# A change to a kernel

A Trainium2 kernel in raw Bass. Each change is traced through the code before it is run; then its result is given, and at the end why.

## The inputs

From the reference program:

~~~python
D_MODEL = 1024
BATCH = 1
SEQ = 256
DEPTH = 1
NSA_WIDTH = D_MODEL // 2
POOL_WIDTH = D_MODEL // 4
SGU_WIDTH = D_MODEL // 4
MIX_WIDTH = NSA_WIDTH + POOL_WIDTH + SGU_WIDTH
NSA_HEADS = 8
NSA_KV_GROUPS = 2
HEADS_PER_GROUP = NSA_HEADS // NSA_KV_GROUPS
HEAD_DIM = NSA_WIDTH // NSA_HEADS
KV_WIDTH = NSA_KV_GROUPS * HEAD_DIM
GATE_WIDTH = NSA_HEADS * 3
CMP_STRIDE = 16
CMP_LEN = 2 * CMP_STRIDE
CMP_HIDDEN = 2 * HEAD_DIM
SEL_BLOCK = 64
SEL_TOPK = 16
N_LOCAL_SEL = 2
SEL_RATIO = SEL_BLOCK // CMP_STRIDE
SEL_AGG = (1.0, 2.0, 2.0, 2.0, 1.0)
FORCE_SCORE = 1e9
WINDOW = 512
Q_BLOCK = 128
REL_BUCKETS = 32
REL_MAX_DIST = 1024
POOL_WINDOWS = (2, 4, 8, 16)
POOL_GROUPS = len(POOL_WINDOWS)
POOL_CH = POOL_WIDTH // POOL_GROUPS
SGU_GROUPS = 4
SGU_CH = SGU_WIDTH // SGU_GROUPS
SGU_CHUNK = 128
IN_WIDTHS = (NSA_WIDTH, KV_WIDTH, KV_WIDTH, KV_WIDTH, KV_WIDTH, KV_WIDTH, KV_WIDTH,
             GATE_WIDTH, POOL_WIDTH, SGU_WIDTH, SGU_WIDTH)
MEM_LEN = 256
def setup_inputs(seed=0):
    out = dict(first_inputs(seed))
    for name, value in second_inputs(seed + 1).items():
        if name != "x":
            out[name + "_2"] = value
    return out
def setup_inputs(seed=0):
    import zlib
    import numpy as np
    out = dict(_drawn_inputs(seed))
    spreads = {}
    factors = {'cmp_b1': 8.0,
     'cmp_b2': 8.0,
     'sgu_norm_b': 8.0,
     'conv_b': 6.864,
     'mlstm_head_norm_w_2': 7.432}
    for name, (base, spread) in spreads.items():
        noise = np.random.default_rng([zlib.crc32(name.encode()), seed]).standard_normal(out[name].shape)
        drawn = base * np.exp(spread * noise) if base else spread * noise
        out[name] = __import__('jax').numpy.asarray(drawn.astype(out[name].dtype))
    for name, factor in factors.items():
        out[name] = (out[name] * factor).astype(out[name].dtype)
    return out
~~~

## The kernel

This version passes the check below. Parts that the changes do not touch are left out, as marked.

~~~python
from contextlib import ExitStack
import concourse.bass as bass
from concourse import mybir
F32 = mybir.dt.float32
F32R = mybir.dt.float32r
ALU = mybir.AluOpType
ACT = mybir.ActivationFunctionType
AX = mybir.AxisListType
P = 128
S = 256
META = 16
T = META + S
D = 1024
KT = D // P
HEADS, GROUPS, HD = 8, 2, 64
NCMP = 15
CSTRIDE = 16
CMP_FIRST = P // CSTRIDE - 1
FFN_TILES = 22
E_TILES = 16
GELU_HEAD = 1
MEM_HEADS = 4
LHEADS = 4
EPS = 1e-6
MASKED = -1.0e30
SLOTS = 4
AHEAD = SLOTS - 1
_LAYOUT = [("kc", 1), ("vc", 1), ("vsw", 2), ("ks", 1), ("kw", 1), ("cmp", 4), ("q", 4), ("gates", 1), ("sgu_v", 2), ("sgu_u", 2),
           ("pool", 2), ("mk", 8), ("sgu_mix", 0), ("pool_mix", 0), ("w_out", 8), ("mv", 4), ("mq", 8), ("mv2", 4),
           ("mo", 8), ("up", 44), ("down", 24), ("conv_in", 64), ("conv_out", 16), ("lgates", 1), ("lk", 8),
           ("lq", 8), ("lv", 16), ("oz", 32), ("lout", 16)]
CHUNK = {}
NCHUNKS = 0
# ... lines 34 to 40 stand in the diff
    TILE[_name] = _t
    _t += _TILES.get(_name, _n)
_COLS = [("g_mix_pre", 8), ("g_mix_post", 8), ("g_mem_pre", 8), ("g_mem_kv", 8), ("g_mem_post", 8),
         ("g_ffn_pre", 8), ("g_ffn_post", 8), ("g_conv", 8), ("g_mlstm", 8), ("g_final", 8),
         ("pool_scale", 2), ("cmp_b1", 2), ("cmp_b2k", 1), ("cmp_b2v", 64), ("cmp_pos", 32), ("cmp_w2", 128),
         ("sgu_g", 256), ("sgu_b", 256), ("sgu_bias", 256), ("sgu_w", 512), ("pool_w", 128), ("pool_inv", 512),
# ... lines 47 to 53 left out
NORM_X, NORM_MEM, NORM_MIX, NORM_X1, NORM_MEMOUT, NORM_X2, NORM_FFN, NORM_H0, NORM_H1, NORM_FINAL = range(10)
PRE_X, PRE_H1 = range(2)
RAW_X1, RAW_X2, RAW_H0, RAW_H1 = range(4)
ACT_MEM = 4
ACT_FFN = ACT_MEM + MEM_HEADS
ACT_CONV = ACT_FFN + FFN_TILES
ACT_LSTM = ACT_CONV + E_TILES
SQ_H1, SQ_FINAL = 32, 40
# ... lines 62 to 64 left out
def span(k, w):
    return slice(k * w, (k + 1) * w) if isinstance(k, int) else bass.ds(k * w, w)
class Chain:
    def __init__(self, eng, sem):
        self.eng, self.sem, self.count = eng, sem, 0
# ... lines 70 to 75 left out
    def note(self, ins):
        ins.then_inc(self.sem, 1)
        self.count += 1
        return ins
    def wait(self):
        self.eng.wait_ge(self.sem, self.count + self.earlier)
# ... lines 82 to 88 stand in the diff
        def sem(name):
            return ctx.enter_context(nc.semaphore(name))
        def psum(name, cols):
            return ctx.enter_context(nc.psum_tensor(name, [P, cols], F32))
        raw = sb("raw", [P, SLOTS, D])
        w_hi = sb("w_hi", [P, SLOTS, D], F32R)
        w_lo = sb("w_lo", [P, SLOTS, D], F32R)
        XR = sb("XR", [P, KT, T])
# ... lines 97 to 100 left out
        AH = sb("AH", [P, E_TILES * T], F32R)
        AL = sb("AL", [P, E_TILES * T], F32R)
        cst = sb("cst", [P, NCOLS])
        ident = sb("ident", [P, P])
# ... lines 105 to 108 left out
        SQ = sb("SQ", [P, KT, T])
        root = sb("root", [P, T])
        rstd = sb("rstd", [P, T])
# ... lines 112 to 115 left out
        small = sb("small", [P, 160])
        AR = sb("AR", [P, 12200])
        def col(name, i=0, w=1):
            return cst[:, COL[name] + i:COL[name] + i + w]
        def ar(off, *dims):
            n = 1
            for d in dims:
                n *= d
            v = AR[:, off:off + n]
            if len(dims) == 1:
                return v
            if len(dims) == 2:
                return v.rearrange("p (a b) -> p a b", a=dims[0])
            if len(dims) == 3:
                return v.rearrange("p (a b c) -> p a b c", a=dims[0], b=dims[1])
            return v.rearrange("p (a b c d) -> p a b c d", a=dims[0], b=dims[1], c=dims[2])
        bias = ar(0, HEADS, S)
# ... lines 133 to 155 left out
        stats = ar(11520, 2, 6)
        mv = ar(11532, 2, 2)
        rs2 = ar(11536, 2)
        mx4 = ar(11540, 4)
        sm4 = ar(11544, 4)
        rc4 = ar(11548, 4)
# ... lines 162 to 167 stand in the diff
        vn = sqv[:, 1024:1536].rearrange("p (a b) -> p a b", a=2)
        yv = Y[:, :, :].rearrange("p a b -> p (a b)")
        pT = yv[:, 0:544].rearrange("p (a b) -> p a b", a=2)
        wA = yv[:, 544:1088].rearrange("p (a b) -> p a b", a=2)
        wB = yv[:, 1088:1632].rearrange("p (a b) -> p a b", a=2)
        pd = yv[:, 1632:2144].rearrange("p (a b) -> p a b", a=2)
# ... lines 174 to 214 left out
        SC = psum("scores", 1024)
# ... lines 216 to 222 left out
        bias_stored, bias_loaded, out_stored = sem("bias_stored"), sem("bias_loaded"), sem("out_stored")
        weights_loaded = [sem(f"weights_loaded{s}") for s in range(SLOTS)]
        hi_ready, lo_ready, chunk_done = sem("hi_ready"), sem("lo_ready"), sem("chunk_done")
        evacuated = [sem("evacuated0"), sem("evacuated1")]
        consts_ready = sem("consts_ready")
        sgu_masked = sem("sgu_masked")
        sq_ready, stat_ready, root_ready = sem("sq_ready"), sem("stat_ready"), sem("root_ready")
# ... lines 230 to 232 left out
        normed, normed_hi, normed_lo = sem("normed"), sem("normed_hi"), sem("normed_lo")
# ... lines 234 to 236 left out
        act_ready, act_hi, act_lo = sem("act_ready"), sem("act_hi"), sem("act_lo")
# ... lines 238 to 251 left out
            sem("m_scores"), sem("m_max"), sem("m_exped"), sem("m_probs"), sem("m_turned"), sem("m_copied"), sem("m_outs"))
        f_init, f_gelu = sem("f_init"), sem("f_gelu")
        c_sig = sem("c_sig")
        g_raw, g_ln, g_rows, g_turned, g_cols = (
            sem("g_raw"), sem("g_ln"), sem("g_rows"), sem("g_turned"), sem("g_cols"))
        l_vturned, l_vcopied = sem("l_vturned"), sem("l_vcopied")
        l_scores, l_rows, l_decay, l_masked, l_probs, l_num, l_hn, l_sq, l_stat, l_root = (
# ... lines 259 to 264 stand in the diff
        def wait_evacuated(eng, t, i=0):
            eng.wait_ge(evacuated[t % 2], t // 2 + 1 + 2 * i)
        def wait_chunk(eng, n, i=0):
            eng.wait_ge(chunk_done, n + 1 + 4 * i)
        def freed(ins, t):
            ins.then_inc(evacuated[t % 2], 1)
        def wait_y(eng, update):
            eng.wait_ge(y_ready, 7 * update + 7)
            wait_evacuated(eng, TILE[("w_out", "mo", "down")[update]] + KT - 1)
        def a_hi(k, w=S):
            return AH[:, span(k, w)]
        def a_lo(k, w=S):
            return AL[:, span(k, w)]
        def wait_rstd(eng, e):
            eng.wait_ge(rstd_ready, max(e, 1))
        def raw_parts(lo):
            return (lambda k: XH[:, k, lo:T]), (lambda k: XL[:, k, lo:T])
        def l_in(part, lo):
            return lambda k: part[:, (8 + k) * T + lo:(9 + k) * T]
        def l_out(part, k):
            if k < 8:
                return (XH if part is AH else XL)[:, k, 0:S]
            return (MH if part is AH else ML)[:, k - 8, :]
# ... lines 288 to 293 left out
        def _(sp):
            sp.dma_start(rb[0:32, :], rel_bias).then_inc(rel_loaded, 16)
            sp.dma_start(hot[0:33, :], onehot).then_inc(rel_loaded, 16)
            for c in range(2):
                sp.dma_start(XR[:, 4 * c:4 * c + 4, META:T], x_in[:, 4 * c:4 * c + 4, :]).then_inc(x_loaded[c], 16)
            sp.dma_start(cst[:, 0:GAINS], params[:, 0:GAINS]).then_inc(gains_loaded, 16)
            def load(n, i=0):
                if n >= SLOTS:
                    sp.wait_ge(lo_ready, n - SLOTS + 1 + 4 * i)
                sp.dma_start(raw[:, n % SLOTS, :], weights[n + 4 * i]).then_inc(weights_loaded[n % SLOTS], 16)
# ... lines 304 to 306 left out
            sp.dma_start(mem_raw, mem_in).then_inc(mem_loaded, 16)
            sp.dma_start(cst[:, GAINS:NCOLS], params[:, GAINS:NCOLS]).then_inc(params_loaded, 16)
            load(3)
            sp.dma_start(XR[:, :, 0:META], meta_in).then_inc(meta_loaded, 16)
            rounds = (NCHUNKS - SLOTS) // SLOTS
            with sp.Fori(0, rounds) as i:
                for s in range(SLOTS):
# ... lines 314 to 323 stand in the diff
            def sum_squares(ready, lo):
                ready(0)
                for m in range(1, KT - 1):
                    ready(m)
                    ins = nc.gpsimd.tensor_tensor(SS[:, lo:T], SQ[:, 0, lo:T] if m == 1 else SS[:, lo:T], SQ[:, m, lo:T], ALU.add)
                    if m < KT - 2:
                        chain.link(ins)
                ins.then_inc(sum_ready, 1)
            def sum_pairs(count, lo):
                for k in range(0, KT, 2):
                    pool.wait_ge(sq_ready, 8 * count + k + 2)
                    nc.gpsimd.tensor_tensor(SQ[:, k, lo:T], SQ[:, k, lo:T], SQ[:, k + 1, lo:T], ALU.add).then_inc(pair_summed, 1)
            def rest(pre, lo, h, l):
                for k in range(1, KT, 2):
                    pool.wait_ge(normed_hi, 8 * pre + k + 1)
                    nc.gpsimd.tensor_tensor(l(k), SQ[:, k, lo:T], h(k).bitcast(F32), ALU.subtract).then_inc(rest_pool, 1)
            nc.gpsimd.memset(ones_d[:, :], 1.0 / D).then_inc(consts_ready, 1)
            nc.gpsimd.memset(ones_h[:, :], 1.0 / 512).then_inc(consts_ready, 1)
            nc.gpsimd.memset(ones_1[:, :], 1.0).then_inc(consts_ready, 1)
            chain.link(nc.gpsimd.memset(ident[:, :], 0.0))
# ... lines 344 to 346 left out
            nc.gpsimd.affine_select(out=sel[:, :, :], in_=sel[:, :, :], compare_op=ALU.not_equal, fill=1.0, base=0,
                                    pattern=[[-1, LHEADS], [0, P]], channel_multiplier=1).then_inc(consts_ready, 1)
# ... lines 349 to 353 left out
            for half in (4, 2, 1):
                ins = nc.gpsimd.tensor_tensor(KTm[:, 0:half, :], KTm[:, 0:half, :], KTm[:, half:2 * half, :], ALU.add)
# ... lines 356 to 369 left out
            pool.dma_start(bias_rows, vec[0:HEADS, :]).then_inc(bias_stored, 16)
# ... lines 371 to 388 left out
            for update, name in enumerate(("w_out", "mo", "down")):
                if name == "down":
                    def ffn_pool(p, i, hidden, rest):
# ... lines 392 to 395 left out
                        nc.gpsimd.tensor_tensor(rest, Ft[:, p % 2, :], hidden.bitcast(F32), ALU.subtract).then_inc(act_lo, 1)
# ... lines 397 to 401 left out
                sum_squares(lambda m: wait_evacuated(pool, TILE[name] + m), META)
                wait_rstd(pool, (NORM_MIX, NORM_MEMOUT, NORM_FFN)[update])
                wait_y(pool, update)
                for k in (POOL_FROM, POOL_FROM + 1):
                    chain.link(nc.gpsimd.tensor_tensor(Y[:, k, META:T], Y[:, k, META:T], rstd[:, META:T], ALU.mult))
                    nc.gpsimd.tensor_tensor(XR[:, k, META:T], XR[:, k, META:T], Y[:, k, META:T], ALU.add).then_inc(x_updated_pool, 1)
                sum_pairs(update + 1, 0 if name == "down" else META)
            with pool.Fori(0, E_TILES) as i:
                pool.wait_ge(c_conv, i + 1)
                nc.gpsimd.tensor_tensor(Yc, Yc, rstd[:, :], ALU.mult).then_inc(c_scaled, 1)
            sum_squares(lambda m: pool.wait_ge(sq_ready, SQ_H1 + m + 1), 0)
            rest(PRE_H1, 0, l_in(AH, 0), l_in(AL, 0))
# ... lines 414 to 416 left out
                                        pattern=[[1, S]], channel_multiplier=-1).then_inc(l_masked, 1)
                nc.gpsimd.affine_select(out=Dl[:, S:S + P], in_=Dl[:, S:S + P], compare_op=ALU.is_ge, fill=0.0,
                                        base=0, pattern=[[1, P]], channel_multiplier=-1).then_inc(l_masked, 1)
            l_mask(0)
            for h in range(LHEADS):
                if h + 1 < LHEADS:
# ... lines 423 to 429 stand in the diff
            def hi(n, i=0):
                act.wait_ge(weights_loaded[n % SLOTS], 16 * (n // SLOTS + 1) + 16 * i)
                if n >= SLOTS:
                    act.wait_ge(chunk_done, n - SLOTS + 1 + 4 * i)
                nc.scalar.activation(w_hi[:, n % SLOTS, :], raw[:, n % SLOTS, :], ACT.Copy).then_inc(hi_ready, 1)
            def ahead(n, i=0):
                if n + AHEAD < NCHUNKS:
                    hi(n + AHEAD, i)
            def load_root():
                nc.scalar.activation(small[:, 157:158], eps_col, ACT.Sqrt)
            def take_root(e, w, lo, dst=root, loaded=False):
                if not loaded:
                    load_root()
                act.wait_ge(stat_ready, e + 1)
                nc.scalar.activation(dst[:, lo:T], OB[1][:, 0:w], ACT.Sqrt, bias=eps_col).then_inc(root_ready, 1)
            def to_hi(pre, lo, dst, k):
                act.wait_ge(normed, 8 * pre + k + 1)
                nc.scalar.activation(dst(k), SQ[:, k, lo:T], ACT.Copy).then_inc(normed_hi, 1)
# ... lines 448 to 452 left out
            def raw_to_hi(lo, u, gain):
                dst = raw_parts(lo)[0]
                for k in range(KT):
                    wait_x(u, k)
                    nc.scalar.activation(dst(k), XR[:, k, lo:T], ACT.Copy, scale=col(gain, k)).then_inc(raw_hi, 1)
            def square_x(lo, update):
                for k in range(0, KT, 2):
                    wait_x(update, k + 1)
                    nc.scalar.activation(SQ[:, k:k + 2, lo:T], XR[:, k:k + 2, lo:T], ACT.Square).then_inc(sq_ready, 2)
            def to_y(t, m, gain, n):
                if m == KT // 2:
                    load_root()
                if m == KT - 1:
                    wait_chunk(act, n)
                    nc.scalar.activation(SQ[:, m, META:T], acc(t)[:, 0:S], ACT.Square).then_inc(last_sq, 1)
                    freed(nc.scalar.activation(Y[:, m, META:T], acc(t)[:, 0:S], ACT.Copy, scale=col(gain, m)), t)
                else:
                    wait_chunk(act, n)
                    nc.scalar.activation(Y[:, m, META:T], acc(t)[:, 0:S], ACT.Copy, scale=col(gain, m)).then_inc(y_ready, 1)
# ... lines 472 to 475 left out
            for k in range(0, KT, 2):
                if k % 4 == 0:
                    act.wait_ge(x_loaded[k // 4], 16)
                nc.scalar.activation(SQ[:, k:k + 2, META:T], XR[:, k:k + 2, META:T], ACT.Square).then_inc(sq_ready, 2)
# ... lines 480 to 487 left out
            nc.scalar.activation(vec[0:HEADS, :], OB[0][0:HEADS, :], ACT.Copy).then_inc(bias_copied, 1)
            n, t = CHUNK["kc"], TILE["kc"]
            wait_chunk(act, n)
            for g in range(GROUPS):
                src = acc(t)[g * HD:(g + 1) * HD, 0:S]
# ... lines 493 to 496 left out
            chain.wait()
# ... lines 498 to 500 left out
            nc.scalar.activation(KTm[:, :, :], mem_raw, ACT.Square).then_inc(mem_sq, 1)
# ... lines 502 to 506 left out
            nc.scalar.activation(root_m[:, 0:S], PTB[:, 0:S], ACT.Sqrt, bias=eps_col).then_inc(root_ready, 1)
            for c in range(4):
                ahead(CHUNK["cmp"] + c)
            for j in range(4):
# ... lines 511 to 514 left out
                if j == 0:
                    act.wait_ge(cmp_hidden, 1)
                    nc.scalar.activation(hk, OB[1][:, 0:32], ACT.Gelu_apprx_tanh, bias=col("cmp_b1", 0)).then_inc(cmp_copied, 1)
                    act.wait_ge(hc_zero, 1)
                    for r in range(4):
                        nc.scalar.activation(hc[:, :, r, 0:NCMP], OB[0][:, 0:32].rearrange("p (g c) -> p g c", g=2)[:, :, 0:NCMP],
                                             ACT.Gelu_apprx_tanh, bias=col("cmp_b1", 1)).then_inc(cmp_copied, 1)
# ... lines 522 to 526 left out
            def out_hi(j):
                act.wait_ge(outs, j + 1)
                nc.scalar.activation(a_hi(j), OB[j % 2][:, 0:S], ACT.Copy).then_inc(act_hi, 1)
            def fill_act(h):
                if h == 0:
                    t = TILE["sgu_v"]
                    wait_chunk(act, CHUNK["sgu_v"] + 1)
                    freed(nc.scalar.activation(vg[:, :, :], acc(t)[:, :].rearrange("p (a b) -> p a b", a=2), ACT.Copy), t)
                    act.wait_ge(cp_turned, 1)
                    nc.scalar.activation(PcT[:, :, :], OB[0][:, 0:512].rearrange("p (g t) -> p g t", g=2),
                                         ACT.Copy).then_inc(cp_copied, 1)
                if h == GELU_HEAD:
# ... lines 539 to 542 left out
                    wait_evacuated(act, TILE["sgu_v"])
                    nc.scalar.activation(vg[:, :, :], vg[:, :, :], ACT.Gelu_apprx_tanh).then_inc(sgu_gelu, 1)
                if h == 2:
# ... lines 546 to 551 left out
                    nc.scalar.activation(rs2, mv[:, :, 1], ACT.Sqrt, bias=eps_col).then_inc(sgu_root, 1)
            for h in range(HEADS):
# ... lines 554 to 557 left out
                for b in range(4):
                    lo, w = (P * b, P) if b < 2 else (S * (b - 1), S)
                    last = nc.scalar.activation(Sx[:, lo:lo + w], Sx[:, lo:lo + w], ACT.Exp, bias=mx4[:, b:b + 1],
                                                accum_out=sm4[:, b:b + 1])
                    if b < 3:
                        chain.note(last)
                chain.wait()
# ... lines 565 to 578 left out
                if h == 0:
                    act.wait_ge(mem_normed, 1)
                    nc.scalar.activation(MH[:, :, :], mem_raw, ACT.Copy).then_inc(mem_hi, 1)
                act.wait_ge(turned, h + 1)
                nc.scalar.activation(PTx[:, :, :], PTB[:, :].rearrange("p (b t) -> p b t", b=2)[:, :, 0:384],
                                     ACT.Copy).then_inc(copied, 1)
                fill_act(h)
            for j in range(2):
                wait_evacuated(act, TILE["pool_mix"])
                wait_evacuated(act, TILE["pool_mix"] + 1)
                nc.scalar.activation(a_hi(4 + j), t512[:, j * S:(j + 1) * S], ACT.Copy).then_inc(mix_hi, 1)
            for j in range(2):
                act.wait_ge(sgu_gated, 1)
                nc.scalar.activation(a_hi(6 + j), vg[:, j, :], ACT.Copy).then_inc(mix_hi, 1)
# ... lines 593 to 613 left out
            def m_exp(h):
# ... lines 615 to 617 left out
                for b in range(2):
                    last = nc.scalar.activation(Em[:, h % 2, b, :], SC[:, (h % 2) * 512 + b * S:(h % 2) * 512 + (b + 1) * S],
                                                ACT.Exp, bias=small[:, 16 + 2 * h + b:17 + 2 * h + b],
                                                accum_out=small[:, 24 + 2 * h + b:25 + 2 * h + b])
# ... lines 622 to 624 left out
            def m_copy(h):
# ... lines 626 to 628 left out
                nc.scalar.activation(PTm[:, h % 2, :, :], PTB[:, (h % 2) * 512:(h % 2) * 512 + 512].rearrange("p (m t) -> p m t", m=2),
                                     ACT.Copy).then_inc(m_copied, 1)
            def m_hi(h):
                act.wait_ge(m_outs, h + 1)
                nc.scalar.activation(AH[:, 2 * h * S:(2 * h + 2) * S], OB[h % 2][:, :], ACT.Copy).then_inc(act_hi, 1)
# ... lines 634 to 663 left out
            def ffn_act(p, i, hidden):
                for v in range(2):
# ... lines 666 to 668 left out
                    nc.scalar.activation((Gt, Vt)[v][:, p % 2, :], Ut[:, v, :], ACT.Identity, bias=taps[:, span(p + 2 * i, 1), 4 * v + 3],
                                         scale=taps[:, span(p + 2 * i, 1), 4 * v + 2]).then_inc(f_init, 1)
# ... lines 671 to 675 left out
            def ffn_hidden(p, i, dst):
                act.wait_ge(act_ready, p + 1 + 2 * i)
                nc.scalar.activation(dst, Ft[:, p % 2, :], ACT.Copy).then_inc(act_hi, 1)
# ... lines 679 to 696 left out
            def conv_act(i):
# ... lines 698 to 704 left out
                nc.scalar.activation(a_hi(i, T), Fc, ACT.Copy).then_inc(act_hi, 1)
            with act.Fori(0, E_TILES) as i:
                conv_act(i)
            for m in range(KT):
# ... lines 709 to 712 left out
                nc.scalar.activation(XH[:, m, :], XR[:, m, :], ACT.Copy, scale=col("g_mlstm", m)).then_inc(raw_hi, 1)
                nc.scalar.activation(SQ[:, m, :], XR[:, m, :], ACT.Square).then_inc(sq_ready, 1)
# ... lines 715 to 720 left out
            for m in range(KT):
                ahead(CHUNK["lq"] + m)
                if m == 0:
                    wait_evacuated(act, TILE["lgates"])
                    nc.scalar.activation(gx[0:36, :], gx[0:36, :], ACT.Identity, bias=col("gate_b")[0:36]).then_inc(g_raw, 1)
# ... lines 726 to 728 left out
                    nc.scalar.activation(gl[32:36, :], ge[32:36, :], ACT.Ln, bias=ones_1[32:36, 0:1]).then_inc(g_ln, 1)
            def decay(h):
# ... lines 731 to 737 left out
                chain.wait()
                nc.scalar.activation(Dl[0:META, 384:640], PTB[0:META, 0:S], ACT.Exp,
                                     bias=acol[0:META, 0, h:h + 1]).then_inc(l_decay, 1)
# ... lines 741 to 752 left out
            def l_hi(e):
                wait_evacuated(act, TILE["oz"] + 8 * (e // 4) + 4 + e % 4)
                nc.scalar.activation(l_out(AH, e), hn[:, e % 4, :], ACT.Copy).then_inc(act_hi, 1)
            for h in range(LHEADS):
                n0, t0 = CHUNK["oz"] + 8 * h, TILE["oz"] + 8 * h
                if h + 1 < LHEADS:
                    decay(h + 1)
                act.wait_ge(l_hn, h + 1)
                nc.scalar.activation(sqh[:, :, :], hn[:, :, :], ACT.Square).then_inc(l_sq, 1)
                for m in range(4):
# ... lines 763 to 766 left out
                    freed(nc.scalar.activation(so[:, m, :], acc(t0 + m)[:, 0:S], ACT.Sigmoid), t0 + m)
                    if m == 1:
                        act.wait_ge(l_stat, h + 1)
                        nc.scalar.activation(lroot, PTB[:, 512:512 + S], ACT.Sqrt, bias=eps_col).then_inc(l_root, 1)
                for m in range(4):
                    n, t = n0 + 4 + m, t0 + 4 + m
                    ahead(n)
                    wait_chunk(act, n)
                    nc.scalar.activation(tz[:, m % 2, :], acc(t)[:, 0:S], ACT.Sigmoid).then_inc(z_sig, 1)
# ... lines 776 to 788 stand in the diff
                for k in range(0, KT, 2):
                    pe.wait_ge(pair_summed, 4 * count + k // 2 + 1)
                    last = nc.tensor.matmul(OB[1][:, 0:w], ones_d[:, :], SQ[:, k, T - w:T], start=(k == 0), stop=(k == KT - 2))
                last.then_inc(stat_ready, 1)
            def stat_sum(e, count, last_ready, w):
                pe.wait_ge(sum_ready, count)
                nc.tensor.matmul(OB[1][:, 0:w], ones_d[:, :], SS[:, T - w:T], start=True, stop=False)
                last_ready()
                nc.tensor.matmul(OB[1][:, 0:w], ones_d[:, :], SQ[:, KT - 1, T - w:T], start=False, stop=True).then_inc(stat_ready, 1)
            def stat_y(e, count):
                stat_sum(e, count, lambda: pe.wait_ge(last_sq, count), S)
            def keep_warm(products):
                for _ in range(products):
                    nc.tensor.matmul(SC[:, 0:P], ones_d[:, :], ident[:, :], start=True, stop=True)
            def begin(n, t, first, i=0):
                pe.wait_ge(lo_ready, n + 1 + 4 * i)
                if first and t >= 2:
                    pe.wait_ge(evacuated[t % 2], t // 2 + 2 * i)
            def chunk(n, t, xh, xl, w, i=0, k0=0, nk=KT, total=KT, ready=None, order=None):
                begin(n, t, k0 == 0, i)
                s = n % SLOTS
                order = order or range(k0, k0 + nk)
                for k in order:
                    j = k - k0
                    if ready:
                        ready(k)
                    wh, wl = w_hi[:, s, j * P:(j + 1) * P], w_lo[:, s, j * P:(j + 1) * P]
                    nc.tensor.matmul(acc(t)[:, 0:w], wh, xh(k), start=(k0 == 0 and k == order[0]), stop=False)
                    nc.tensor.matmul(acc(t)[:, 0:w], wh, xl(k), start=False, stop=False)
                    last = nc.tensor.matmul(acc(t)[:, 0:w], wl, xh(k), start=False, stop=(k0 + nk == total and k == order[-1]))
                last.then_inc(chunk_done, 1)
# ... lines 820 to 822 left out
            def pair_tokens(n, t, xh, xl, between=None):
# ... lines 824 to 834 left out
                last.then_inc(chunk_done, 2)
# ... lines 836 to 859 left out
            for c in range(2):
# ... lines 861 to 869 left out
                last.then_inc(chunk_done, 2)
            chunk(CHUNK["q"], TILE["q"], xh, xl, S)
            wait_evacuated(pe, TILE["cmp"])
# ... lines 873 to 875 left out
            nc.tensor.transpose(OB[0][:, 0:32], ch[32:64, P:S], ident[32:64, 32:64]).then_inc(cmp_hidden, 1)
# ... lines 877 to 902 left out
            def sgu_products():
# ... lines 904 to 906 left out
                pe.wait_ge(evacuated[t % 2], t // 2)
# ... lines 908 to 913 left out
            def pool_products():
                pe.wait_ge(pool_diff, 1)
                pw = col("pool_w", 0, 128).rearrange("p (a b) -> p a b", a=2)
                for r in range(2):
                    t = TILE["pool_mix"] + r
                    pe.wait_ge(evacuated[t % 2], t // 2)
# ... lines 920 to 950 left out
            def pv(h):
# ... lines 952 to 955 left out
                if g == 0 and j >= 2:
                    pe.wait_ge(act_lo, j - 1)
# ... lines 958 to 1027 left out
            def m_pv(h):
# ... lines 1029 to 1031 left out
                if h >= 2:
                    pe.wait_ge(act_lo, ACT_MEM + h - 1)
# ... lines 1034 to 1061 left out
            for m in range(KT):
                chunk(CHUNK["mo"] + m, TILE["mo"] + m, a_hi, a_lo, S,
                      ready=(lambda k: pe.wait_ge(act_lo, ACT_MEM + k // 2 + 1)) if m == 0 else None)
# ... lines 1065 to 1074 left out
            for m in range(KT):
                for c in range(3):
                    chunk(CHUNK["down"] + 3 * m + c, TILE["down"] + m, ffn_hi, ffn_lo, S, k0=8 * c,
                          nk=min(8, FFN_TILES - 8 * c), total=FFN_TILES,
                          ready=(lambda k: pe.wait_ge(act_lo, ACT_FFN + k + 1)) if m == 0 else None)
# ... lines 1080 to 1089 left out
            for m in range(KT):
                for c in range(2):
                    chunk(CHUNK["conv_out"] + 2 * m + c, TILE["conv_out"] + m, lambda k: a_hi(k, T), lambda k: a_lo(k, T), T,
                          k0=8 * c, total=E_TILES, ready=(lambda k: pe.wait_ge(act_lo, ACT_CONV + k + 1)) if m == 0 else None)
            chunk(CHUNK["lgates"], TILE["lgates"], xha, xla, T, ready=raw_ready(RAW_H1))
            stat_sum(NORM_H1, 4, lambda: pe.wait_ge(sq_ready, SQ_H1 + KT), T)
# ... lines 1096 to 1125 left out
            def l_pv(h):
# ... lines 1127 to 1129 left out
                parts = ((0, P, Pl[:, 0:S], 0), (1, P, Pl[:, S:S + P], P), (2, META, Pl[0:META, 384:640], 0))
# ... lines 1131 to 1137 left out
                last.then_inc(l_num, 1)
            def v_turn(m):
# ... lines 1140 to 1147 left out
                nc.tensor.transpose(o[0:META, 2 * P:3 * P], lvT[:, m % 2, 0:META], ident[:, :]).then_inc(l_vturned, 1)
# ... lines 1149 to 1157 left out
            v_turn(E_TILES - 1)
            pe.wait_ge(l_vcopied, E_TILES)
            for h in range(LHEADS):
                l_pv(h)
                if h + 1 < LHEADS:
                    l_bcast(h + 1)
                    l_qk(h + 1)
                n, t = CHUNK["oz"] + 8 * h, TILE["oz"] + 8 * h
                for m in range(2):
                    chunk(n + m, t + m, l_in(AH, META), l_in(AL, META), S)
                pe.wait_ge(l_summed, h + 1)
                for v in range(2):
                    last = nc.tensor.matmul(PTB[:, 512:512 + S], ones_h[:, :], sqh[:, v, :], start=(v == 0), stop=(v == 1))
# ... lines 1171 to 1181 stand in the diff
            V = nc.vector
            def lo(n, i=0):
                dve.wait_ge(hi_ready, n + 1 + 4 * i)
                s = n % SLOTS
                V.tensor_tensor(w_lo[:, s, :], raw[:, s, :], w_hi[:, s, :].bitcast(F32), ALU.subtract).then_inc(lo_ready, 1)
            def ahead(n, i=0):
                if n + AHEAD < NCHUNKS:
                    lo(n + AHEAD, i)
            def reciprocal_root(e, a):
                dve.wait_ge(root_ready, e + 1)
                V.reciprocal(rstd[:, a:T], root[:, a:T]).then_inc(rstd_ready, 1)
                wait_rstd(dve, e)
            def apply_norm(pre, gain, a, h, l, k):
                if k < KT:
                    V.scalar_tensor_tensor(out=SQ[:, k, a:T], in0=XR[:, k, a:T], scalar=col(gain, k), in1=rstd[:, a:T],
                                           op0=ALU.mult, op1=ALU.mult).then_inc(normed, 1)
                k -= 2
                if k >= 0 and k % 2 == 0:
                    dve.wait_ge(normed_hi, 8 * pre + k + 1)
                    V.tensor_tensor(l(k), SQ[:, k, a:T], h(k).bitcast(F32), ALU.subtract).then_inc(normed_lo, 1)
# ... lines 1202 to 1205 left out
            def post_norm(e, update, gain, a, between=None):
                reciprocal_root(e, META)
                wait_y(dve, update)
                scaled = chain.count
# ... lines 1210 to 1219 left out
            def add(k, update, scaled):
                dve.wait_ge(vec_steps, scaled + k // 2 + 1)
                V.tensor_tensor(XR[:, k:k + 2, META:T], XR[:, k:k + 2, META:T], Y[:, k:k + 2, META:T], ALU.add).then_inc(x_updated, 1)
            V.memset(rb[32:33, :], MASKED).then_inc(consts_ready, 1)
            V.memset(small[:, 158:159], EPS).then_inc(consts_ready, 1)
# ... lines 1225 to 1234 left out
            for g in range(GROUPS):
                src = acc(t)[g * HD:(g + 1) * HD, 0:S]
# ... lines 1237 to 1246 left out
            chain.wait()
            pos = col("cmp_pos", 0, 32).rearrange("p (a b) -> p a b", a=2)
            for v in range(2):
                for g in range(GROUPS):
                    src = KC2[:, v, g, :].rearrange("p (c l) -> p l c", l=CSTRIDE)
# ... lines 1252 to 1255 left out
            chain.wait()
            rf = RF[:, :, :, :, :].rearrange("p a b c d -> p (a b c d)")
            V.tensor_copy(AH[:, 2048:3072], rf).then_inc(cmp_in, 1)
            dve.wait_ge(cmp_in, 1)
            V.tensor_tensor(AL[:, 2048:3072], rf, AH[:, 2048:3072].bitcast(F32), ALU.subtract).then_inc(cmp_in, 1)
# ... lines 1261 to 1289 left out
            chain.wait()
# ... lines 1291 to 1295 left out
            chain.wait()
# ... lines 1297 to 1304 left out
            chain.wait()
# ... lines 1306 to 1311 left out
            def compressed_scores():
# ... lines 1313 to 1321 left out
                chain.wait()
# ... lines 1323 to 1340 left out
            def out_lo(j):
                dve.wait_ge(act_hi, j + 1)
                V.tensor_tensor(a_lo(j), OB[j % 2][:, 0:S], a_hi(j).bitcast(F32), ALU.subtract).then_inc(act_lo, 1)
            sbias = col("sgu_bias", 0, 256).rearrange("p (a b) -> p a b", a=2)
            def fill_dve(h):
                if h == 1:
# ... lines 1347 to 1349 left out
                    chain.wait()
# ... lines 1351 to 1503 left out
            def ffn_taps(p, v, i):
# ... lines 1505 to 1508 left out
                V.scalar_tensor_tensor(out=dst[:, 2:S], in0=Ut[:, v, 0:S - 2], scalar=taps[:, span(p + 2 * i, 1), 4 * v],
                                       in1=dst[:, 2:S], op0=ALU.mult, op1=ALU.add).then_inc(u_tapped, 1)
# ... lines 1511 to 1523 left out
            V.tensor_tensor(rstd2, rstd[:, :], rstd[:, :], ALU.mult).then_inc(squared_rstd, 1)
# ... lines 1525 to 1527 left out
            def conv_dve(i):
# ... lines 1529 to 1538 left out
                V.scalar_tensor_tensor(out=Yc, in0=CX[:, 0:T], scalar=ctaps[:, span(i, 1), 0], in1=Yc, op0=ALU.mult, op1=ALU.add).then_inc(c_conv, 1)
# ... lines 1540 to 1551 left out
                V.tensor_tensor(a_lo(i, T), Fc, a_hi(i, T).bitcast(F32), ALU.subtract).then_inc(act_lo, 1)
# ... lines 1553 to 1578 left out
            for m in range(KT):
# ... lines 1580 to 1583 left out
                if m == 2:
# ... lines 1585 to 1587 left out
                    chain.wait()
                    dve.wait_ge(g_ln, 1)
                    chain.link(V.tensor_tensor(lf[0:LHEADS, :], lf[32:36, :], gl[32:36, :], ALU.subtract))
                if m == 3:
                    chain.link(V.tensor_tensor_scan(gF[0:LHEADS, :], gone[0:LHEADS, :], lf[0:LHEADS, :], 0.0, ALU.mult, ALU.add))
                    V.tensor_tensor(gA[0:LHEADS, :], gx[0:LHEADS, :], gF[0:LHEADS, :], ALU.subtract).then_inc(g_rows, 1)
                    dve.wait_ge(g_rows, 1)
                    chain.link(V.tensor_tensor_scan(gM[0:LHEADS, :], gone[0:LHEADS, :], gA[0:LHEADS, :], 0.0, ALU.mult, ALU.max))
                if m == 4:
                    V.tensor_scalar(negM, gM[0:LHEADS, :], -1.0, None, ALU.mult).then_inc(g_rows, 1)
                    dve.wait_ge(g_rows, 2)
                    V.tensor_tensor(negFM, negM, gF[0:LHEADS, :], ALU.subtract).then_inc(g_rows, 1)
                if m == 6:
# ... lines 1601 to 1603 left out
                    chain.wait()
                    last.then_inc(g_cols, 1)
            def l_weights(h):
                dve.wait_ge(l_scores, h + 1)
                dve.wait_ge(l_masked, 2 * h + 2)
                V.tensor_tensor(Pl[:, 0:S], SC[:, 0:S], Dl[:, 0:S], ALU.mult).then_inc(l_probs, 1)
                V.tensor_tensor(Pl[:, S:S + P], SC[:, S:S + P], Dl[:, S:S + P], ALU.mult).then_inc(l_probs, 1)
                V.tensor_tensor(Pl[0:META, 384:640], SC[0:META, 512:512 + S], Dl[0:META, 384:640], ALU.mult).then_inc(l_probs, 1)
            def v_copy(m):
# ... lines 1613 to 1617 left out
                chain.wait()
# ... lines 1619 to 1628 left out
            def l_lo(e):
                dve.wait_ge(act_hi, base_hi + e + 1)
                V.tensor_tensor(l_out(AL, e), hn[:, e % 4, :], l_out(AH, e).bitcast(F32), ALU.subtract).then_inc(act_lo, 1)
            for h in range(LHEADS):
                n, t = CHUNK["oz"] + 8 * h, TILE["oz"] + 8 * h
                dve.wait_ge(l_num, h + 1)
# ... lines 1635 to 1648 left out
                if h + 1 < LHEADS:
                    l_weights(h + 1)
                dve.wait_ge(l_root, h + 1)
                chain.link(V.reciprocal(rhead, lroot))
# ... lines 1653 to 1655 left out
                for m in range(4):
                    e = 4 * h + m
                    ahead(n + 4 + m)
                    wait_evacuated(dve, t + m)
                    chain.link(V.scalar_tensor_tensor(out=hn[:, m, :], in0=hn[:, m, :], scalar=col("head_norm", e), in1=so[:, m, :],
                                                      op0=ALU.mult, op1=ALU.mult))
                    dve.wait_ge(z_sig, e + 1)
                    chain.link(V.tensor_tensor(hn[:, m, :], hn[:, m, :], tz[:, m % 2, :], ALU.mult))
                    freed(V.tensor_tensor(hn[:, m, :], acc(t + 4 + m)[:, 0:S], hn[:, m, :], ALU.mult), t + 4 + m)
# ... lines 1665 to 1680 stand in the diff
def _pack_weights(np, a):
    ar = np.arange
    def lin(w):
        return [_tiles(np, w, ar(m * P, (m + 1) * P)) for m in range(w.shape[1] // P)]
    def pad(c):
        return np.concatenate([c, np.zeros((P, D - c.shape[1]), c.dtype)], axis=1)
    def narrow(w, at):
        out = np.zeros((D, P), w.dtype)
        out[:, at] = w
        return _tiles(np, out, ar(P))
# ... lines 1691 to 1696 stand in the diff
    def pairs_of(name, tiles):
        return [tiles[m ^ 1 if (CHUNK[name] + m - m % 2) % SLOTS == SLOTS - 1 else m] for m in range(len(tiles))]
    parts = lin(kc) + lin(vc) + lin(vs) + lin(vw) + lin(ks) + lin(kw)
    for r in (0, D):
        parts += [_tiles(np, a["cmp_w1"][0, kv].reshape(2048, P)[r:r + D], ar(P)) for kv in range(2)]
    parts += [_tiles(np, q, p) for p in pairs] + [narrow(gt, ar(24))] + pairs_of("sgu_v", lin(v)) + lin(u) + lin(pin)
    rows = np.concatenate(pairs + [ar(512, 1024)])
    mv = lin(a["w_mv"][0])
    parts += lin(a["w_mk"][0]) + lin(a["w_out"][0][rows]) + pairs_of("mv", mv[0:4]) + lin(a["w_mq"][0]) + pairs_of("mv2", mv[4:8])
    parts += lin(a["w_mo"][0])
    up = a["w_up"][0]
    for j in range(FFN_TILES):
        parts += [_tiles(np, up, ar(c, c + P)) for c in (j * P, (FFN_TILES + j) * P)]
    parts += deep(a["w_down"][0])
    cin = a["conv_in_w_2"][0]
    for e in range(E_TILES):
        for part in (1, 2, 3, 0):
            parts.append(_tiles(np, cin, ar(part * 2048 + e * P, part * 2048 + (e + 1) * P)))
    parts += deep(a["conv_out_w_2"][0])
    lq, lk, lv, lo, lz, lg = np.split(a["mlstm_in_w_2"][0], [1024, 2048, 4096, 6144, 8192], axis=1)
    parts += [narrow(lg, np.concatenate([ar(4), ar(32, 36)]))] + lin(lk) + lin(lq) + lin(lv)
# ... lines 1718 to 1724 stand in the diff
def _pack_params(np, a):
    def cols(v):
        return v.reshape(-1, P).T
    def rows(v):
        return np.broadcast_to(v[None, :], (P, v.shape[0]))
    f = {}
# ... lines 1731 to 1735 left out
    f["g_final"] = cols(a["final_norm_w_2"])
    f["cmp_b2k"] = np.concatenate([a["cmp_b2"][0, 0]] * 2)[:, None]
    f["cmp_b2v"] = rows(a["cmp_b2"][0, 1])
    f["cmp_pos"] = a["cmp_pos"][0].reshape(2, 16, P).transpose(2, 0, 1).reshape(P, 32)
    f["cmp_w2"] = a["cmp_w2"][0].transpose(1, 0, 2).reshape(P, 128)
# ... lines 1741 to 1757 left out
    return np.concatenate([f[name] for name, _ in _COLS], axis=1)
# ... lines 1759 to 1766 left out
def kernel(**inputs):
# ... lines 1768 to 1771 left out
    order = [j + 4 * g for j in range(4) for g in range(2)]
    def feature_major(v):
        return v.T.reshape(KT, P, -1).transpose(1, 0, 2)
    arrays = {
        "weights": _pack_weights(np, a),
        "x_t": feature_major(a["x"][0]),
# ... lines 1778 to 1791 stand in the diff
~~~

## The check

Each version is built for the chip and then run in the instruction-level simulator with its race detector on. The run must end, and the outputs must be finite and agree with the reference within bounds. A version can fail by a data race, a semaphore race, a deadlock, NaN or inf, wrong values, a read of memory that it has not written, or a refusal by the build. The simulator fills memory that was never written with NaN and refuses most reads of bytes that still belong to an earlier tile.

## Change 1, to the kernel above

~~~diff
--- before.py
+++ after.py
@@ -34,7 +34,7 @@
 for _name, _n in _LAYOUT:
     CHUNK[_name] = NCHUNKS
     NCHUNKS += _n
-_TILES = dict(sgu_v=1, cmp=1, vsw=1, sgu_mix=1, pool_mix=2, mv=2, mv2=2, down=8, conv_out=8, lout=8)
+_TILES = dict(sgu_v=1, cmp=1, vsw=1, sgu_mix=1, pool_mix=2, mv=2, mv2=2, down=8, conv_out=8, lout=2)
 TILE = {}
 _t = 0
 for _name, _n in _LAYOUT:
@@ -82,7 +82,7 @@
     def link(self, ins):
         self.note(ins)
         self.wait()
-def build(nc, weights, x_in, mem_in, meta_in, params, rel_bias, onehot, out, bias_rows):
+def build(nc, weights, x_in, mem_in, meta_in, params, final_gain, rel_bias, onehot, out, bias_rows):
     with ExitStack() as ctx:
         def sb(name, shape, dt=F32):
             return ctx.enter_context(nc.sbuf_tensor(name, shape, dt))
@@ -162,6 +162,10 @@
         t512 = ar(11552, 512)
         ch = ar(4096, S)
         SS = sb("SS", [P, T])
+        final_row = ar(3584, D)
+        scaled = ar(0, 2, 512)
+        final = ar(1024, 2, D)
+        squares = [ar(at, 512) for at in (3072, 4608, 5120, 5632)]
         sqv = SQ[:, :, :].rearrange("p a b -> p (a b)")
         uT = sqv[:, 0:512].rearrange("p (a b) -> p a b", a=2)
         vg = sqv[:, 512:1024].rearrange("p (a b) -> p a b", a=2)
@@ -259,6 +263,9 @@
             sem("l_scores"), sem("l_rows"), sem("l_decay"), sem("l_masked"), sem("l_probs"), sem("l_num"),
             sem("l_hn"), sem("l_sq"), sem("l_stat"), sem("l_root"))
         z_sig = sem("z_sig")
+        row_loaded, half_done, half_squared, half_based, final_root, final_rstd, final_ready = (
+            sem("row_loaded"), sem("half_done"), sem("half_squared"), sem("half_based"), sem("final_root"), sem("final_rstd"),
+            sem("final_ready"))
         vec_steps, act_steps, pool_steps = sem("vec_steps"), sem("act_steps"), sem("pool_steps")
         def acc(t):
             return ACC[t % 2]
@@ -314,10 +321,10 @@
                     load(SLOTS + s, i)
             for n in range(SLOTS * (rounds + 1), NCHUNKS):
                 load(n)
-            for k in range(KT):
-                sp.wait_ge(normed, 8 * 2 + k + 1)
-                sp.dma_start(out[k * P:(k + 1) * P, :], SQ[:, k, META:T]).then_inc(out_stored, 16)
-            sp.wait_ge(out_stored, 16 * KT)
+            for b in range(2):
+                sp.wait_ge(final_ready, 2 * b + 2)
+                sp.dma_start(out[b * P:(b + 1) * P, :], final[:, b, :]).then_inc(out_stored, 16)
+            sp.wait_ge(out_stored, 32)
         @block.gpsimd
         def _(pool):
             chain = Chain(pool, pool_steps)
@@ -423,7 +430,8 @@
                     l_mask(h + 1)
                 pool.wait_ge(l_sq, h + 1)
                 nc.gpsimd.tensor_tensor(sqh[:, 0:2, :], sqh[:, 0:2, :], sqh[:, 2:4, :], ALU.add).then_inc(l_summed, 1)
-            sum_squares(lambda m: pool.wait_ge(sq_ready, SQ_FINAL + m + 1), META)
+            pool.wait_ge(l_num, LHEADS)
+            pool.dma_start(final_row, final_gain).then_inc(row_loaded, 16)
         @block.scalar
         def _(act):
             chain = Chain(act, act_steps)
@@ -776,13 +784,27 @@
                     if m:
                         l_hi(4 * h + m - 1)
                 l_hi(4 * h + 3)
-            for m in range(KT):
-                n, t = CHUNK["lout"] + 2 * m, TILE["lout"] + m
-                ahead(n)
-                ahead(n + 1)
-                wait_evacuated(act, t)
-                nc.scalar.activation(SQ[:, m, META:T], XR[:, m, META:T], ACT.Square).then_inc(sq_ready, 1)
-            take_root(NORM_FINAL, S, META)
+            load_root()
+            def square_half(i):
+                if i % 2 == 0:
+                    act.wait_ge(half_done, i // 2 + 1)
+                else:
+                    wait_chunk(act, CHUNK["lout"] + 8 * (i // 2) + 7)
+                src = acc(TILE["lout"] + i)[:, :] if i < 2 else SC[:, span(i - 2, 512)]
+                return nc.scalar.activation(squares[i], src, ACT.Square, accum_out=small[:, 40 + i:41 + i])
+            for c in range(16):
+                ahead(CHUNK["lout"] + c)
+                if c == 9:
+                    for b in range(2):
+                        square_half(b).then_inc(half_squared, 1)
+            for b in range(2):
+                chain.link(square_half(2 + b))
+                act.wait_ge(half_based, 1)
+                nc.scalar.activation(small[:, 46 + b:47 + b], small[:, 42 + b:43 + b], ACT.Sqrt, bias=small[:, 44 + b:45 + b],
+                                     scale=1.0 / D).then_inc(final_root, 1)
+            for b in range(2):
+                act.wait_ge(final_rstd, b + 1)
+                nc.scalar.activation(final[:, b, 0:512], scaled[:, b, :], ACT.Copy, scale=small[:, 48 + b:49 + b]).then_inc(final_ready, 1)
         @block.tensor
         def _(pe):
             def stat_x(e, count, w):
@@ -1171,11 +1193,34 @@
                 last.then_inc(l_stat, 1)
                 for m in range(2, 8):
                     chunk(n + m, t + m, l_in(AH, META), l_in(AL, META), S)
-            for m in range(KT):
-                for c in range(2):
-                    chunk(CHUNK["lout"] + 2 * m + c, TILE["lout"] + m, lambda k: l_out(AH, k), lambda k: l_out(AL, k), S, k0=8 * c, total=E_TILES,
-                          ready=(lambda k: pe.wait_ge(act_lo, ACT_LSTM + k + 1)) if m == 0 else None)
-            stat_sum(NORM_FINAL, 5, lambda: pe.wait_ge(sq_ready, SQ_FINAL + KT), S)
+            def rows_product(n, o, x, j, b, last):
+                w = n % SLOTS
+                hi, lo = (p(j)[:, b * P:(b + 1) * P] for p in x)
+                c = slice((j % 2) * 512, (j % 2 + 1) * 512)
+                nc.tensor.matmul(o, hi, w_hi[:, w, c], start=False, stop=False)
+                nc.tensor.matmul(o, hi, w_lo[:, w, c], start=False, stop=False)
+                return nc.tensor.matmul(o, lo, w_hi[:, w, c], start=False, stop=last)
+            x = (lambda k: l_out(AH, k)), (lambda k: l_out(AL, k))
+            t = TILE["lout"]
+            for half in range(2):
+                o = [acc(t + b)[:, :] if half == 0 else SC[:, span(b, 512)] for b in range(2)]
+                for b in range(2):
+                    if half == 0:
+                        pe.wait_ge(evacuated[(t + b) % 2], (t + b) // 2)
+                    for f in range(4):
+                        nc.tensor.matmul(o[b][:, f * P:(f + 1) * P], XR[:, 4 * half + f, META + b * P:META + (b + 1) * P], ident[:, :],
+                                         is_transpose=True, start=(f == 0), stop=False)
+                for c in range(8):
+                    n = CHUNK["lout"] + 8 * half + c
+                    pe.wait_ge(lo_ready, n + 1)
+                    if half == 0:
+                        pe.wait_ge(act_lo, ACT_LSTM + 2 * c + 2)
+                    for b in range(2):
+                        for j in (2 * c, 2 * c + 1):
+                            last = rows_product(n, o[b], x, j, b, j == 15)
+                        if b == 0 and c == 7:
+                            last.then_inc(half_done, 1)
+                    last.then_inc(chunk_done, 1)
         @block.vector
         def _(dve):
             chain = Chain(dve, vec_steps)
@@ -1665,16 +1710,24 @@
                     if m:
                         l_lo(e - 1)
                 l_lo(4 * h + 3)
-            for m in range(KT):
-                n, t = CHUNK["lout"] + 2 * m, TILE["lout"] + m
-                ahead(n)
-                ahead(n + 1)
-                wait_chunk(dve, n + 1)
-                freed(V.tensor_tensor(XR[:, m, META:T], acc(t)[:, 0:S], XR[:, m, META:T], ALU.add), t)
-            reciprocal_root(NORM_FINAL, META)
-            for k in range(KT):
-                V.scalar_tensor_tensor(out=SQ[:, k, META:T], in0=XR[:, k, META:T], scalar=col("g_final", k), in1=rstd[:, META:T],
-                                       op0=ALU.mult, op1=ALU.mult).then_inc(normed, 1)
+            dve.wait_ge(row_loaded, 16)
+            for c in range(16):
+                ahead(CHUNK["lout"] + c)
+                if c == 10:
+                    dve.wait_ge(half_squared, 2)
+                    chain.note(V.tensor_scalar(small[:, 44:46], small[:, 40:42], 1.0 / D, EPS, ALU.mult, ALU.add))
+                    for b in range(2):
+                        last = V.tensor_tensor(scaled[:, b, :], acc(TILE["lout"] + b)[:, :], final_row[:, 0:512], ALU.mult)
+                        if b == 0:
+                            chain.note(last)
+                    chain.wait()
+                    last.then_inc(half_based, 1)
+            for b in range(2):
+                dve.wait_ge(final_root, b + 1)
+                V.reciprocal(small[:, 48 + b:49 + b], small[:, 46 + b:47 + b]).then_inc(final_rstd, 1)
+                dve.wait_ge(final_rstd, b + 1)
+                V.scalar_tensor_tensor(out=final[:, b, 512:1024], in0=SC[:, span(b, 512)], scalar=small[:, 48 + b:49 + b],
+                                       in1=final_row[:, 512:1024], op0=ALU.mult, op1=ALU.mult).then_inc(final_ready, 1)
 def _tiles(np, w, cols):
     k = w.shape[0] // P
     return w[:, cols].reshape(k, P, len(cols)).transpose(1, 0, 2).reshape(P, -1)
@@ -1691,6 +1744,9 @@
     def deep(w):
         rows = [w[r:r + D] for r in range(0, w.shape[0], D)]
         return [pad(_tiles(np, r, ar(m * P, (m + 1) * P))) for m in range(KT) for r in rows]
+    def wide(w):
+        return [w[r:r + 2 * P, c:c + 512].reshape(2, P, 512).transpose(1, 0, 2).reshape(P, D)
+                for c in range(0, D, 512) for r in range(0, w.shape[0], 2 * P)]
     w = a["w_in"][0]
     q, kc, vc, ks, vs, kw, vw, gt, pin, u, v = np.split(w, np.cumsum([512] + [128] * 6 + [24, 256, 256]), axis=1)
     pairs = [np.concatenate([ar(j * HD, (j + 1) * HD), ar((j + 4) * HD, (j + 5) * HD)]) for j in range(4)]
@@ -1718,7 +1774,7 @@
     o, z = lin(lo), lin(lz)
     for h in range(LHEADS):
         parts += o[4 * h:4 * h + 4] + z[4 * h:4 * h + 4]
-    parts += deep(a["mlstm_out_w_2"][0])
+    parts += wide(a["mlstm_out_w_2"][0])
     out = np.stack(parts)
     assert out.shape == (NCHUNKS, P, D)
     return out
@@ -1778,14 +1834,15 @@
         "mem_t": feature_major(a["mem"][0]),
         "meta_t": feature_major(a["meta_tokens_2"]),
         "params": _pack_params(np, a),
+        "final_gain": np.broadcast_to(a["final_norm_w_2"][None, :], (P, D)),
         "rel_bias": a["rel_bias"][:, order],
         "onehot": _onehot(np),
     }
     arrays = {k: np.ascontiguousarray(v) for k, v in arrays.items()}
     nc = bacc.Bacc("TRN2", target_bir_lowering=False, num_devices=1)
     args = [nc.dram_tensor(k, v.shape, F32, kind="ExternalInput").ap() for k, v in arrays.items()]
-    out = nc.dram_tensor("out_t", (D, S), F32, kind="ExternalOutput").ap()
+    out = nc.dram_tensor("out", (S, D), F32, kind="ExternalOutput").ap()
     bias_rows = nc.dram_tensor("bias_rows", (HEADS, 512), F32, kind="Internal").ap()
     build(nc, *args, out, bias_rows)
     r = run(nc, [arrays], core_ids=[0])
-    return np.ascontiguousarray(r.results[0]["out_t"].T)[None]
+    return np.ascontiguousarray(r.results[0]["out"])[None]
~~~

### Trace

1. Hunks in order.
 - `_TILES`: `lout` goes from 8 tiles to 2.
 - `build` gains `final_gain`.
 - New AR views: `scaled` 0–1023, `final` 1024–3071, `squares` at 3072, 4608, 5120 and 5632 (512 each), `final_row` 3584–4607.
 - Seven new semaphores.
 - SP: two stores from `final`, gated on `final_ready`.
 - Pool: the last `sum_squares` goes; a DMA into `final_row` after `l_num` comes.
 - ACT: `square_half`, the roots, the scaling of the left half.
 - PE: token-major output product, left half in ACC, right half in SC, seeded by transposes of XR.
 - DVE: `scaled`, reciprocals, scaling of the right half.
 - Host: `wide` packing, `final_gain` array, `out` as (S, D).

2. Packing and product. `wide` runs c over 0 and 512, and r over 0, 256, …, 1792, giving 16 chunks of [128, 1024]. The first eight are the left columns. Chunk c holds k-tiles 2c and 2c+1, at columns 0–511 and 512–1023. `rows_product` takes `(j % 2) * 512` and stationary `p(j)[:, b*P:(b+1)*P]`. With c=0, j=0,1; with c=3, j=6,7; with c=7, j=14,15. The result is [128 tokens, 512 features], so `out` as (S, D) matches and 16 chunks keep NCHUNKS.

3. Do the seeds survive the accumulation? The f=0 transpose has `start=True`, which clears the bank's bits. f=1..3 have `start=False`, find clear bits, overwrite and set them. The Trainium skill's PSUM page states that an fp32 transpose sets the bits on its outputs and that only 1- or 2-byte transposes never add. The products then add onto all 512 columns. Output is one 2 KiB bank, which is legal. Operands are SBUF, `XR` and `ident` both F32.

4. Are the banks free? `pe.wait_ge(evacuated[(t + b) % 2], (t + b) // 2)` covers both ACC tiles. SC was last read by `l_weights(3)` on DVE, whose three `l_probs` increments feed the PE's `l_pv(3)`; further, half 0 waits `act_lo` up to ACT_LSTM+16, which DVE raises later than that. Half 1 writes SC only after it. Closed by `pe.wait_ge(act_lo, ACT_LSTM + 2 * c + 2)`.

5. Chunk counters and deadlock. Each c raises `chunk_done` by 1, as before. ACT at c=9 issues `hi` for chunk 12, which waits for lout chunk 8 to be done, then squares 0 and 1 wait for `half_done` 1 and chunk 7, both already reached. DVE at c=10 issues `lo(13)`, needing the `hi(13)` that ACT issues at c=10 after its squares, and then waits `half_squared` 2. Square 2 waits `half_done` 2, raised by the last b=0 matmul of half 1; square 3 waits for chunk 15. No cycle appears.

6. PSUM neighbours. While PE works on b=1, ACT reads b=0: ACC[0] against ACC[1], or SC columns 0–511 against 512–1023, which are different 2 KiB banks. DVE's read of ACC follows `half_squared` 2. DVE's read of SC bank b follows `final_root` b+1, which ACT raises after `chain.link(square_half(2 + b))`. No collision is seen.

7. AR overlap. `squares`, `scaled` and `final` are first written after half 0 is finished, which needs all sixteen `act_lo` increments of the LSTM, so the heads' readers are done. `final_row` is written earlier, after `pool.wait_ge(l_num, LHEADS)`, when `hn`, `so`, `tz` and `sqh` are still in use. Where those views stand is in omitted lines, so their overlap with 3584–4607 cannot be decided. DVE reads the row after `dve.wait_ge(row_loaded, 16)`.

8. Statistics. The `accum_out` columns 40–43 are followed by 44–45 = sum/D + EPS, then Sqrt(1/D · column 42+b + column 44+b). The formula is right. ACT's wait on `half_based` is met by the second `scaled` multiply, while column 44 came two DVE instructions earlier; VectorE is a strict FIFO queue per the skill. The trailing `chain.wait()` holds back only later DVE work. It does order the first `scaled` multiply before the reciprocals, and so before `final_rstd`, which ACT awaits before reading `scaled`. A data hazard on column 44 is a small residual doubt; `chain.wait()` then `last.then_inc(g_cols, 1)` has the same form.

9. The output semaphore. Who raises `final_ready`? ACT, once per b, in
 `nc.scalar.activation(final[:, b, 0:512], ...).then_inc(final_ready, 1)`,
and DVE, once per b, in
 `V.scalar_tensor_tensor(out=final[:, b, 512:1024], ...).then_inc(final_ready, 1)`.
SP waits `sp.wait_ge(final_ready, 2 * b + 2)`: 2 for b=0, 4 for b=1. Value 4 needs all four. Value 2 is meant to be ACT b=0 plus DVE b=0. Can another pair give 2?

10. Run by hand. ACT issues square 2, sqrt (`final_root` 1), square 3, sqrt (`final_root` 2), and only then enters its second loop, where it copies b=0. DVE on `final_root` 1 takes the reciprocal (`final_rstd` 1) and scales b=0: `final_ready` 1. That can be over while ACT is still squaring bank 3. On `final_root` 2, DVE takes the second reciprocal and scales b=1. ACT, from the same moment, runs its b=0 copy of 512 columns.

11. Does any line put DVE's b=1 increment behind ACT's b=0 copy? DVE's waits in that loop are `final_root` b+1 and its own `final_rstd` b+1. ACT raises both roots before either copy, and no ACT copy signals DVE. So DVE b=0 plus DVE b=1 can bring `final_ready` to 2 with `final[:, 0, 0:512]` unwritten, and SP then stores that row block. The wait at 2 can be met by unordered increments from two engines.

12. Remaining places. `sp.wait_ge(out_stored, 32)` equals two stores of 16. The removed XR additions are replaced by the transposes, and the PE's earlier gate product already depended on the final XR through `raw_hi`. The new STT has one PSUM input and one SBUF tensor, legal for VectorE. The DRAM argument order of `arrays` puts `final_gain` after `params`, as in `build`.

13. Weighing. The arithmetic, banks and counters hold in the printed lines. The `final_ready` wait at 2 is ambiguous whatever the actual timing, and a race detector that checks which increments can satisfy a wait should object to it. Because the wait itself is ambiguous, a semaphore race is the likelier label; the resulting unordered store of `final` against ACT's write would be the data-race form of the same fault. The forecast is a semaphore race on `final_ready`.

Verdict before the run: it fails with a semaphore race (chance of passing: 10 in 100).

### Result

The version failed with a semaphore race.

~~~text
SemaphoreRace: SP (I-116) waits for semaphore $222 final_ready >= 2, which can be met by DVE (I-9075) (incremented it to 1), Activation (I-1882) (incremented it to 2) and also by DVE (I-9075) (incremented it to 1), Activation (I-1882) (incremented it to 2), Activation (I-1884) (incremented it to 4): on hardware the wait may pass after either.
~~~

## Trying a fix

Steps 9 to 11 found this fault. SP I-116 is the b=0 wait on `final_ready`, $222, for 2. DVE I-9075 and Activation I-1882 are its intended pair, counts 1 and 2. I-1884 reaches 4, so an unlisted increment makes 3. Each row block needs its own count.

~~~diff
--- before.py
+++ after.py
@@ -266,5 +266,5 @@
         row_loaded, half_done, half_squared, half_based, final_root, final_rstd, final_ready = (
             sem("row_loaded"), sem("half_done"), sem("half_squared"), sem("half_based"), sem("final_root"), sem("final_rstd"),
-            sem("final_ready"))
+            [sem(f"final_ready{b}") for b in range(2)])
         vec_steps, act_steps, pool_steps = sem("vec_steps"), sem("act_steps"), sem("pool_steps")
         def acc(t):
@@ -323,5 +323,5 @@
                 load(n)
             for b in range(2):
-                sp.wait_ge(final_ready, 2 * b + 2)
+                sp.wait_ge(final_ready[b], 2)
                 sp.dma_start(out[b * P:(b + 1) * P, :], final[:, b, :]).then_inc(out_stored, 16)
             sp.wait_ge(out_stored, 32)
@@ -805,5 +805,5 @@
             for b in range(2):
                 act.wait_ge(final_rstd, b + 1)
-                nc.scalar.activation(final[:, b, 0:512], scaled[:, b, :], ACT.Copy, scale=small[:, 48 + b:49 + b]).then_inc(final_ready, 1)
+                nc.scalar.activation(final[:, b, 0:512], scaled[:, b, :], ACT.Copy, scale=small[:, 48 + b:49 + b]).then_inc(final_ready[b], 1)
         @block.tensor
         def _(pe):
@@ -1728,5 +1728,5 @@
                 dve.wait_ge(final_rstd, b + 1)
                 V.scalar_tensor_tensor(out=final[:, b, 512:1024], in0=SC[:, span(b, 512)], scalar=small[:, 48 + b:49 + b],
-                                       in1=final_row[:, 512:1024], op0=ALU.mult, op1=ALU.mult).then_inc(final_ready, 1)
+                                       in1=final_row[:, 512:1024], op0=ALU.mult, op1=ALU.mult).then_inc(final_ready[b], 1)
 def _tiles(np, w, cols):
     k = w.shape[0] // P
~~~

Each semaphore now receives exactly two increments, one from ACT and one from DVE for the same b, and SP waits for both. No uncounted increment remains, so the other block cannot satisfy the wait. One semaphore is added, within 256 if few are reserved above $222. The remaining risk is a fault the first one hid: the early `final_row` load over omitted AR views, or column 44 read after `half_based`. Chance of passing: 85 in 100.

The patched version passed the check.

The pass confirms that a separate count for each row block clears the race; the patched version was not run on a chip. The patch cures the fault: SP now waits for ACT's and DVE's half of the same block. It gives up no overlap and costs one more semaphore. Matching I-9075, I-1882 and I-1884 to the block 0 and block 1 lines is likely, not printed by the message. The early `final_row` load and the read of column 44 drew no complaint.

## Why change 1 failed

The rule is that, where each increment adds 1 as here, a wait for a count is sound only if each increment it does not count is ordered after the wait, or after the increments it counted. The message gives the form in which the check refuses the rest: a wait that different increments can meet. Before the change, SP waited on `normed`, which in the printed lines DVE alone raises, in the order of the tiles stored. On a chip the output could be wrong too (not run): SP could store rows 0 to 127 with a stale left half, since the code orders nothing there and the overview page says engines synchronize only through semaphores.

The trace in hindsight. The forecast was right. Steps 9 to 11 decided it, and they hold. The message lists an ACT increment, the one to 4, where step 11 named DVE's second product. If the instructions match as said above, the unlisted increment to 3 is that product, and nothing in the printed lines orders it after ACT's first copy. ACT's second copy follows its first in ACT's queue and waits for `final_rstd` at 2, which DVE raises behind its first product, so it is ordered after both counted increments and could not alone make the wait unsound. Two details slip without harm. Step 6 pairs ACT's read of `ACC[0]` with PE's work on `ACC[1]`, but ACT squares the left half only after its `hi` for chunk 12 has waited for chunk 8, when PE has left both ACC tiles. The "bank 3" of step 10 is the second bank of SC, which square 3 reads. Steps 7 and 12 rested partly on left-out lines (the AR views, the `raw_hi` gates). The doubts over `final_row` and column 44 raised no complaint in the patched version, which keeps those lines; that covers the simulator alone.

To carry over. When two engines increment one semaphore for successive blocks, check whether the next block's increment from one engine can arrive before the current block's increment from the other; if so, the threshold does not identify the block.
